# A change to a kernel

A Trainium2 kernel in Tile for eight cores. Each change is traced through the code before it is run; then its result is given, and at the end why.

## The inputs

From the reference program:

~~~python
D_MODEL = 1024
BATCH = 1
SEQ = 1024
DEPTH = 2
GRID_W = 64
CTX_LEN = 256
N_MIXERS = 2
N_LRU_LAYERS = (DEPTH + 1) // 2
N_ATTN_LAYERS = DEPTH // 2
LRU_WIDTH = D_MODEL
LRU_BLOCKS = 8
LRU_BLOCK_W = LRU_WIDTH // LRU_BLOCKS
CONV_W = 4
LRU_C = 8.0
HEAD_DIM = 128
N_HEADS = D_MODEL // HEAD_DIM
N_KV_HEADS = 2
GROUP = N_HEADS // N_KV_HEADS
WINDOW = 128
QBLOCK = 128
QKV_WIDTH = (N_HEADS + 2 * N_KV_HEADS) * HEAD_DIM
ROPE_BASE = 10000.0
N_EXPERTS = 16
EXPERT_FF = 1024
CAPACITY_FACTOR = 2
NORM_EPS = 1e-6
NEG_INF = -1e30
kernel_name = "hybrid_rglru_swa_ecmoe_diffusion"
_drawn_inputs = setup_float32
def setup_float32(seed: int = 0) -> dict:
    key = jax.random.key(0)
    ks = jax.random.split(key, 24)
    f32 = jnp.float32
    nrm = lambda k, shape, s: jax.random.normal(k, shape, f32) * s
    u = jax.random.uniform(ks[12], (N_LRU_LAYERS, 2, LRU_WIDTH), f32, minval=0.9, maxval=0.999)
    p = u ** (1.0 / LRU_C)
    lru_lambda = jnp.log(p) - jnp.log1p(-p)
    return {
        "x": nrm(ks[0], (BATCH, SEQ, D_MODEL), 1.0),
        "c": nrm(ks[1], (BATCH, D_MODEL), 1.0),
        "ctx": nrm(ks[2], (BATCH, CTX_LEN, D_MODEL), 1.0),
        "c_ctx": nrm(ks[3], (D_MODEL,), 1.0),
        "ada_w": nrm(ks[4], (DEPTH, D_MODEL, 6 * D_MODEL), 0.5 * D_MODEL ** -0.5),
        "ada_b": nrm(ks[5], (DEPTH, 6 * D_MODEL), 0.02),
        "norm1_g": 1.0 + nrm(ks[6], (DEPTH, D_MODEL), 0.02),
        "norm2_g": 1.0 + nrm(ks[7], (DEPTH, D_MODEL), 0.02),
        "lru_w_in": nrm(ks[8], (N_LRU_LAYERS, D_MODEL, 2 * LRU_WIDTH), D_MODEL ** -0.5),
        "lru_conv_w": nrm(ks[9], (N_LRU_LAYERS, CONV_W, LRU_WIDTH), CONV_W ** -0.5),
        "lru_conv_b": nrm(ks[10], (N_LRU_LAYERS, LRU_WIDTH), 0.02),
        "lru_gate_w": nrm(ks[11], (N_LRU_LAYERS, 2, LRU_BLOCKS, LRU_BLOCK_W, 2 * LRU_BLOCK_W), LRU_BLOCK_W ** -0.5),
        "lru_gate_b": nrm(ks[13], (N_LRU_LAYERS, 2, LRU_BLOCKS, 2 * LRU_BLOCK_W), 0.02),
        "lru_lambda": lru_lambda,
        "lru_w_out": nrm(ks[14], (N_LRU_LAYERS, LRU_WIDTH, D_MODEL), LRU_WIDTH ** -0.5),
        "attn_w_qkv": nrm(ks[15], (N_ATTN_LAYERS, D_MODEL, QKV_WIDTH), D_MODEL ** -0.5),
        "attn_sink": nrm(ks[16], (N_ATTN_LAYERS, N_HEADS), 0.5),
        "attn_w_o": nrm(ks[17], (N_ATTN_LAYERS, N_HEADS * HEAD_DIM, D_MODEL), (N_HEADS * HEAD_DIM) ** -0.5),
        "moe_router": nrm(ks[18], (DEPTH, D_MODEL, N_EXPERTS), D_MODEL ** -0.5),
        "moe_w_gate": nrm(ks[19], (DEPTH, N_EXPERTS, D_MODEL, EXPERT_FF), D_MODEL ** -0.5),
        "moe_w_up": nrm(ks[20], (DEPTH, N_EXPERTS, D_MODEL, EXPERT_FF), D_MODEL ** -0.5),
        "moe_w_down": nrm(ks[21], (DEPTH, N_EXPERTS, EXPERT_FF, D_MODEL), EXPERT_FF ** -0.5),
        "final_g": 1.0 + nrm(ks[22], (D_MODEL,), 0.02),
    }
def setup_float32(seed=0):
    import zlib
    import numpy as np
    out = dict(_drawn_inputs(seed))
    spreads = {}
    factors = {'norm1_g': 4.123, 'norm2_g': 7.689, 'lru_gate_b': 8.0, 'attn_sink': 8.0, 'final_g': 2.856}
    for name, (base, spread) in spreads.items():
        noise = np.random.default_rng([zlib.crc32(name.encode()), seed]).standard_normal(out[name].shape)
        drawn = base * np.exp(spread * noise) if base else spread * noise
        out[name] = __import__('jax').numpy.asarray(drawn.astype(out[name].dtype))
    for name, factor in factors.items():
        out[name] = (out[name] * factor).astype(out[name].dtype)
    return out
def setup_inputs():
    return {k: jnp.asarray(v).astype(jnp.bfloat16) for k, v in setup_float32(0).items()}
~~~

## The kernel

This version passes the check below. Parts that the changes do not touch are left out, as marked.

~~~python
import numpy as np
import ml_dtypes
from contextlib import ExitStack
from concourse import mybir
import concourse.bass as bass
BF = mybir.dt.bfloat16
FH = mybir.dt.float16
F32 = mybir.dt.float32
I32 = mybir.dt.int32
ALU = mybir.AluOpType
AF = mybir.ActivationFunctionType
AX = mybir.AxisListType
E8 = ("core_a", "core_b", "hbm")
GROUPS = [list(range(8))]
EPS = 1e-6
NA = 3
def input_shard_spec():
    return {
        "moe_w_gate": (None, E8, None, None),
        "moe_w_up": (None, E8, None, None),
        "moe_w_down": (None, E8, None, None),
        "lru_conv_w": (None, None, E8),
        "lru_conv_b": (None, E8),
        "lru_gate_w": (None, None, E8, None, None),
        "lru_gate_b": (None, None, E8, None),
        "lru_lambda": (None, None, E8),
    }
# ... lines 28 to 62 left out
def kernel(tc, ins, outs):
    nc = tc.nc
    V, S, T, Gp, SY = nc.vector, nc.scalar, nc.tensor, nc.gpsimd, nc.sync
    cst_np, cs_np, mask_np, sel_np, tk_np, cfh_np, id_np = _tables()
    cfh_d = nc.inline_tensor(cfh_np, name="cfh_tab")
# ... lines 68 to 76 left out
    SYNC = mybir.DependencyInfo(mybir.DependencyClass.Sync, mybir.DependencyReason.DATA)
    def after(later, earlier):
        tc.add_manual_dep(later.ins, earlier.ins.name, SYNC, reason="load order")
    def xchg(dst, src, repeat=None, rearrange=None):
        with tc.collective(replica_groups=GROUPS, shared_outs=[dst], sems=1) as cc:
            inc = cc.remote_dma_broadcast_einops(dst, src, remote_sem=cc.sems[0], repeat=repeat, rearrange=rearrange)
            cc.wait_inc(cc.sems[0], inc, acquire=[dst])
    def gather8(dst, src):
        xchg(dst, src, repeat="R p f -> S p R f")
    def a2a(dst, src):
        xchg(dst, src, rearrange="R p S f -> S p R f")
    es = ExitStack()
    cp = es.enter_context(tc.sbuf_pool(name="const", bufs=1))
    wp = es.enter_context(tc.sbuf_pool(name="wring", bufs=8))
    sp = es.enter_context(tc.sbuf_pool(name="small", bufs=3))
    ps = es.enter_context(tc.psum_pool(name="ps", bufs=4))
    ps2 = es.enter_context(tc.psum_pool(name="psw", bufs=2))
    def bank(dt=F32):
        return ps.tile([128, 512], F32, name="a") if dt == F32 else ps.tile([128, 1024], dt, name="at", tag="a")
    def bank2():
        return ps2.tile([128, 1024], F32, name="b")
    neghalf = cp.tile([128, 32], F32, name="neghalf")
    Gp.memset(neghalf[:], -0.5)
    def rstd_of(ms, n, np_=128):
        v = sp.tile([128, n], F32, name=f"rv{n}")
        V.tensor_scalar(v[0:np_], ms, 1.0 / 1024, EPS, op0=ALU.mult, op1=ALU.add)
        r = sp.tile([128, n], F32, name=f"rr{n}")
        Gp.tensor_tensor(r[0:np_], v[0:np_], neghalf[0:np_, 0:n], op=ALU.pow)
        return r
    man = tc.manual_schedule(engines={mybir.EngineType.PE, mybir.EngineType.Activation, mybir.EngineType.DVE, mybir.EngineType.Pool})
    man.__enter__()
    ident_t = cp.tile([128, 128], BF, name="ident")
    ident = ident_t[:]
    SY.dma_start(out=ident, in_=id_d[:, :])
    warm = cp.tile([128, 2], F32, name="warm")
    V.memset(warm[:], 0.0)
    S.activation(warm[:, 0:1], warm[:, 1:2], AF.Tanh)
    rows = cp.tile([36, 128], BF, name="rows")
# ... lines 115 to 119 left out
    rowsB = cp.tile([9, 128], BF, name="rowsB")
    rows2 = cp.tile([26, 128], BF, name="rows2")
    cst = cp.tile([128, 130], F32, name="cst")
    lp_stack = ExitStack()
    lp = lp_stack.enter_context(tc.sbuf_pool(name="lru", bufs=1))
    gt_ = lp_stack.enter_context(tc.sbuf_pool(name="lrut", bufs=2))
    slot = lambda: wp.tile([128, 4096], BF, name="w")
    sl0, sl1, sl2, sl3, sl4, sl5, sl6, sl7 = [slot() for _ in range(8)]
    kf8 = lambda v, f: v.rearrange("p (k f) -> p k f", f=f)
    def ada_load(t, l, off, width):
        SY.dma_start(out=t, in_=ins["ada_w"][l, :, bass.ds(pid * width + off, width)].rearrange("(k p) f -> p k f", p=128))
        return t
# ... lines 132 to 137 left out
    gwt = lp.tile([128, 2, 256], BF, name="gw")
    gw = gwt[:]
    for n_, i2 in enumerate((4, 0, 1, 2, 3)):
        if n_ == 1:
            SY.dma_start(out=w_in[:, :, 1, :], in_=ins["lru_w_in"][0, :, bass.ds(pid * 128 + 1024, 128)].rearrange("(k p) f -> p k f", p=128))
            late.append(SY.dma_start(out=rowsB[0:4, :], in_=ins["lru_conv_w"][0]))
            late.append(SY.dma_start(out=rowsB[4:5, :], in_=ins["lru_conv_b"][:, :]))
            late.append(SY.dma_start(out=rowsB[5:9, :], in_=ins["lru_gate_b"][0].rearrange("d o (g p) -> (d o g) p", p=128)))
        if n_ == 3:
            late.append(SY.dma_start(out=cst[:], in_=cst_d[:, :]))
        xk[i2] = kf8(xslot[i2], 1024)
        xld = SY.dma_start(out=xk[i2], in_=(xsrc[0][:, 2 * i2:2 * i2 + 2, :] if i2 < 4 else xsrc[1]))
        if n_:
            late.append(xld)
    SY.dma_start(out=gw, in_=ins["lru_gate_w"][0, :, 0].rearrange("d i j -> i d j"))
    SY.dma_start(out=w_in[:, :, 0, :], in_=ins["lru_w_in"][0, :, bass.ds(pid * 128, 128)].rearrange("(k p) f -> p k f", p=128))
# ... lines 154 to 163 left out
    sel = cp.tile([48, 2, 128], BF, name="sel")
    SY.dma_start(out=sel[:].rearrange("p e m -> p (e m)"), in_=sel_d[bass.ds(pid, 1), :, :].rearrange("o k m -> (o k) m"))
    tk = cp.tile([128, 2], I32, name="tk")
    SY.dma_start(out=tk[:], in_=tk_d[bass.ds(pid, 1), :, :].rearrange("o k m -> (o k) m"))
    chf = cp.tile([128, 640], FH, name="chf")
    SY.dma_start(out=chf[:], in_=cfh_d[:, :])
    csn = cp.tile([128, 256], F32, name="csn")
    SY.dma_start(out=csn[:], in_=cs_d[bass.ds(pid, 1), :, :].rearrange("o k m -> (o k) m"))
    msk = cp.tile([128, 640], BF, name="msk")
    SY.dma_start(out=msk[:], in_=mask_d[bass.ds(pid, 1), :, :].rearrange("o k m -> (o k) m"))
    snk_r = cp.tile([128, 8], BF, name="snk_r")
    SY.dma_start(out=snk_r[:], in_=ins["attn_sink"][:, :].to_broadcast([128, 8]))
    rbs = []
    for l in range(2):
        rb = cp.tile([128, 8, 16], BF, name=f"rb{l}")
# ... lines 179 to 181 left out
    def wload(src, h):
        t = wp.tile([128, 8, 512], BF, name="w")
        v = src.rearrange("(k p) f -> p k f", p=128)[:, :, h * 512:(h + 1) * 512]
        for q in range(2):
            loads.append(SY.dma_start(out=t[:, 4 * q:4 * q + 4, :], in_=v[:, 4 * q:4 * q + 4, :]))
        return t
    def wload2(src):
        return [wload(src, 0), wload(src, 1)]
    identf = cst[:, 0:128]
    onesf = cst[:, 128:129]
    onesb_t = cp.tile([128, 128], BF, name="onesb")
    onesb = onesb_t[:]
    V.memset(onesb, 1.0)
    uhl = [[lp.tile([128, 1027], FH, name=f"ul{q}") for q in range(2)], [lp.tile([128, 259], FH, name=f"uc{q}") for q in range(2)]]
# ... lines 196 to 199 left out
    def colsof(r, n, name):
        pt = bank(BF)
        T.transpose(pt[:, 0:n], r[:], ident[0:n, 0:n])
        c_ = cp.tile([128, n], F32, name=name)
        V.tensor_copy(c_[:], pt[:, 0:n])
        return c_
# ... lines 206 to 208 left out
    sth = cp.tile([128, 16], F32, name="sth")
    S.activation(sth[:], col[:, 0:16], AF.Tanh, scale=0.5)
    sf = cp.tile([128, 16], F32, name="sf")
    V.scalar_tensor_tensor(sf[:], sth[:], 1.0, col[:, 0:16], op0=ALU.add, op1=ALU.mult)
    sfv = sf[:].rearrange("p (s k) -> p k s", s=2)
    sT = cp.tile([128, 8, 4], FH, name="sT")
# ... lines 215 to 217 left out
    kc = cp.tile([128, 2], F32, name="kc")
    labs = sp.tile([128, 2], F32, name="labs")
    V.scalar_tensor_tensor(labs[:], lam, -1.0, lam, op0=ALU.mult, op1=ALU.min)
    le = sp.tile([128, 2], F32, name="le")
    S.activation(le[:], labs[:], AF.Exp)
    ll = sp.tile([128, 2], F32, name="ll")
    S.activation(ll[:], le[:], AF.Ln, bias=1.0)
    S.activation(warm[:, 0:1], warm[:, 1:2], AF.Tanh)
    lm = sp.tile([128, 2], F32, name="lm")
    V.tensor_scalar(lm[:], lam, 0.0, 4.0, op0=ALU.min, op1=ALU.mult)
    def ada_pe(w, nb, pt, o=0):
        for b in range(nb):
            for k in range(8):
                T.matmul(pt[:, 4 * (o + b):4 * (o + b) + 4], w[:, k, b * 128:(b + 1) * 128], sT[:, k, :], start=k == 0, stop=k == 7)
        return (pt[:, 4 * o:4 * (o + nb)].rearrange("p (b s) -> p b s", s=4),)
    def ada_ev(dst, pv, nb, bias):
        V.tensor_tensor(dst, pv[:, :, 0:2], bias.unsqueeze(2).to_broadcast([128, nb, 2]), op=ALU.add)
        return V.tensor_tensor(dst, dst, pv[:, :, 2:4], op=ALU.add)
    adA = cp.tile([128, 2, 2], F32, name="adA")
# ... lines 237 to 239 left out
    modA0 = cp.tile([128, 8, 4], F32, name="modA0")
# ... lines 241 to 243 left out
    av = [lp.tile([128, 1280], F32, name=f"av{d}") for d in range(2)]
    bv = [lp.tile([128, 1280], F32, name=f"bv{d}") for d in range(2)]
    hv = [lp.tile([128, 1280], F32, name=f"hv{d}") for d in range(2)]
    rsx = cp.tile([128, 10], F32, name="rsx")
    s1 = cp.tile([128, 8, 2], F32, name="s1")
    sh1h = cp.tile([128, 8, 4], FH, name="sh1h")
    ws1 = lp.tile([128, 4096], FH, name="ws1")
    ws = [t[:].bitcast(FH).rearrange("p (q s k f) -> p q s k f", q=2, s=2, k=8) for t in (sl7, ws1)]
    ub = cp.tile([128, 2, 2], F32, name="ub")
    xT = lp.tile([128, 8, 1280], BF, name="xT")
    rbc = lp.tile([128, 1280], F32, name="rbc")
    yv = lp.tile([128, 1280], F32, name="yv")
    xb = lp.tile([128, 1280], F32, name="xb")
    xbh = lp.tile([128, 1280], FH, name="xbh")
    xbl = lp.tile([128, 1280], FH, name="xbl")
    dg = lp.tile([128, 4, 128], BF, name="dg")
    hgb = cp.tile([128, 4], F32, name="hgb")
    CH = [(1024, 256, 1), (0, 512, 0), (512, 512, 0)]
    xtp = [None] * 10
    def x_T(i2):
        pt = ps2.tile([128, 2048], BF, name="bx", tag="b")
        for i in (0, 1):
            for k in range(8):
                T.transpose(pt[:, i * 1024 + k * 128:i * 1024 + (k + 1) * 128], xk[i2][:, i, k * 128:(k + 1) * 128], ident)
            xtp[2 * i2 + i] = pt[:, i * 1024:(i + 1) * 1024].rearrange("p (k t) -> p k t", k=8)
    def evac(i, e):
        if e is S:
            S.activation(xT[:, :, i * 128:(i + 1) * 128], xtp[i], AF.Copy)
        else:
            V.tensor_copy(xT[:, :, i * 128:(i + 1) * 128], xtp[i])
    def stat(i, e):
        xi = xk[i // 2][:, i % 2, :]
        jk = av[0 if e is S else 1][:].bitcast(BF)[:, 0:1024]
        if e is S:
            S.activation(jk, xi, AF.Square, accum_out=rsx[:, i:i + 1])
        else:
            V.scalar_tensor_tensor(jk, xi, 1.0, xi, op0=ALU.mult, op1=ALU.mult, accum_out=rsx[:, i:i + 1])
    def row_rstd(i0, n):
        return i0, n, rstd_of(rsx[:, i0:i0 + n], n)
    def row_bc(i0, n, r):
        pt = bank()
        for i in range(n):
            T.matmul(pt[:, i * 128:(i + 1) * 128], r[:, i:i + 1].to_broadcast([128, 128]), identf, start=True, stop=True)
        S.activation(rbc[:, i0 * 128:(i0 + n) * 128], pt[:, 0:n * 128], AF.Copy)
    tv = lambda tmp: tmp[:, 0:1024].rearrange("p (k f) -> p k f", k=8)
    def ws_tmp(hf, s, e, tmp):
        e.tensor_tensor(tv(tmp), w_in[:, :, hf, :], s1[:, :, s:s + 1].to_broadcast([128, 8, 128]), op=ALU.mult)
    def ws_hi(hf, s, tmp):
        S.activation(ws[hf][:, 0, s], tv(tmp), AF.Copy)
    def ws_lo(hf, s, e, tmp):
        e.tensor_tensor(ws[hf][:, 1, s], tv(tmp), ws[hf][:, 0, s], op=ALU.subtract)
    def mk_ub(hf):
        pt = bank()
        for k in range(8):
            T.matmul(pt[:, 0:4], w_in[:, k, hf, :], sh1h[:, k, :], start=k == 0, stop=k == 7)
        V.tensor_copy(ub[:, hf, :], pt[:, 0:2])
        V.tensor_tensor(ub[:, hf, :], ub[:, hf, :], pt[:, 2:4], op=ALU.add)
    def u_mm(ci, hf):
        o, n, s = CH[ci]
        pt = bank() if hf else bank2()
        for q in range(2):
            for k in range(8):
                T.matmul(pt[:, 0:n], ws[hf][:, q, s, k, :], xT[:, k, o:o + n], start=k == 0 and q == 0, stop=k == 7 and q == 1)
        return pt
    def u_ev(ci, pt):
        o, n, s = CH[ci]
        t = hv[0][:, o:o + n]
        V.tensor_tensor(t, pt[:, 0:n], rbc[:, o:o + n], op=ALU.mult)
        oo = 0 if s else o
        hi, lo = uhl[s][0][:, 1 + oo:1 + oo + n], uhl[s][1][:, 1 + oo:1 + oo + n]
        S.activation(hi, t, AF.Identity, bias=ub[:, 1, s:s + 1])
        V.scalar_tensor_tensor(lo, t, ub[:, 1, s:s + 1], hi, op0=ALU.add, op1=ALU.subtract)
    def conv(ci):
        o, n, s = CH[ci]
        pt = bank()
        oo = 0 if s else o
        for q in range(2):
            for k in range(4):
                T.matmul(pt[:, 0:n], dg[:, k, :], uhl[s][q][:, oo + k:oo + k + n], start=k == 0 and q == 0, stop=k == 3 and q == 1)
        S.activation(xbh[:, o:o + n], pt[:, 0:n], AF.Identity, bias=colB[:, 4:5])
        V.tensor_scalar(xb[:, o:o + n], pt[:, 0:n], colB[:, 4:5], None, op0=ALU.add)
        V.tensor_tensor(xbl[:, o:o + n], xb[:, o:o + n], xbh[:, o:o + n], op=ALU.subtract)
    gst = {}
    def gate_a(ci, d):
        o, n, s = CH[ci]
        pr, pi = bank(), bank()
        for g_, pp in ((0, pr), (1, pi)):
            T.matmul(pp[:, 0:n], gw[:, d, g_ * 128:(g_ + 1) * 128], xbh[:, o:o + n], start=True, stop=False)
            T.matmul(pp[:, 0:n], gw[:, d, g_ * 128:(g_ + 1) * 128], xbl[:, o:o + n], start=False, stop=True)
        thr = gt_.tile([128, 512], F32, name="thr")
        S.activation(thr[:, 0:n], pr[:, 0:n], AF.Tanh, scale=0.5, bias=hgb[:, 2 * d:2 * d + 1])
        a_ = av[d][:, o:o + n]
        S.activation(a_, thr[:, 0:n], AF.Exp, scale=kc[:, d:d + 1], bias=kc[:, d:d + 1])
        a2 = gt_.tile([128, 512], F32, name="a2")
        Gp.tensor_tensor(a2[:, 0:n], a_, a_, op=ALU.mult)
        tl = gt_.tile([128, 512], F32, name="tl")
        S.activation(tl[:, 0:n], thr[:, 0:n], AF.Tanh, scale=kc[:, d:d + 1], bias=kc[:, d:d + 1])
        thi = gt_.tile([128, 512], F32, name="thi")
        S.activation(thi[:, 0:n], pi[:, 0:n], AF.Tanh, scale=0.5, bias=hgb[:, 2 * d + 1:2 * d + 2])
        gst[ci, d] = a2, tl, thi
    def gate_b(ci, d):
        o, n, s = CH[ci]
        a2, tl, thi = gst[ci, d]
        V.scalar_tensor_tensor(hv[d][:, o:o + n], thi[:, 0:n], 1.0, xb[:, o:o + n], op0=ALU.add, op1=ALU.mult)
        V.scalar_tensor_tensor(bv[d][:, o:o + n], a2[:, 0:n], 1.0, tl[:, 0:n], op0=ALU.add, op1=ALU.mult)
    def y_ev(ci, pt):
        o, n, s = CH[ci]
        V.tensor_tensor(yv[:, o:o + n], pt[:, 0:n], rbc[:, o:o + n], op=ALU.mult)
    def sqrt_(ci, d):
        o, n, s = CH[ci]
        S.activation(bv[d][:, o:o + n], bv[d][:, o:o + n], AF.Sqrt, scale=-0.25)
    def scan(ci, d):
        o, n, s = CH[ci]
        sl = slice(o, o + n)
        V.tensor_tensor(bv[d][:, sl], bv[d][:, sl], hv[d][:, sl], op=ALU.mult)
        if d == 0:
            ini = 0.0 if s else (hv[0][:, 1279:1280] if o == 0 else hv[0][:, o - 1:o])
            V.tensor_tensor_scan(hv[0][:, sl], av[0][:, sl], bv[0][:, sl], ini, op0=ALU.mult, op1=ALU.add)
        else:
            ini = 0.0 if s else hv[1][:, o + n:o + n + 1]
            r_ = lambda t: t[:, sl][:, ::-1]
            V.tensor_tensor_scan(r_(hv[1]), r_(av[1]), r_(bv[1]), ini, op0=ALU.mult, op1=ALU.add)
    identh, swaph, onesh, itD, itA = (chf[:, 128 * i:128 * (i + 1)] for i in range(5))
    rbf = [cp.tile([128, 8, 16], F32, name=f"rbf{l}") for l in range(2)]
    xcur = cp.tile([128, 1024], F32, name="xcur")
    xcT = cp.tile([128, 8, 32], F32, name="xcT")
    cols = {}
    def prep_cols():
        mR = modR[:].rearrange("p r (b s) -> p r b s", s=2)
        for nm, boff, nb, first in (("sc2_0", 0, 4, 16), ("sh2_0", 0, 4, 8), ("g1_0", 0, 4, 0), ("g2_0", 0, 4, 24), ("sh1_1", 4, 2, 0),
                                    ("sc1_1", 4, 2, 8), ("g1_1", 6, 4, 0), ("sh2_1", 6, 4, 8), ("sc2_1", 6, 4, 16), ("g2_1", 6, 4, 24)):
            t = cp.tile([128, 8, 2], F32, name=nm)
            r0 = first // nb
            Gp.tensor_copy(t[:].rearrange("p (r b) s -> p r b s", b=nb), mR[:, r0:r0 + 8 // nb, boff:boff + nb, :])
            cols[nm] = t
    def scal(name, sc, g):
        t = cp.tile([128, 8, 2], F32, name=name)
        V.scalar_tensor_tensor(t[:], cols[sc][:], 1.0, g.unsqueeze(2).to_broadcast([128, 8, 2]), op0=ALU.add, op1=ALU.mult)
        return t
    def bc_parts(name, parts):
        gcol = cols[name][:, :, 0]
        hi = cp.tile([128, 8], FH, name="bhi_" + name)
        V.tensor_copy(hi[:], gcol)
        src = [hi]
        if parts == 2:
            lo = cp.tile([128, 8], FH, name="blo_" + name)
            V.tensor_tensor(lo[:], gcol, hi[:], op=ALU.subtract)
            src.append(lo)
        return src
    def bcast(name, src):
        pt = bank2()
        for k in range(8):
            for q, sq_ in enumerate(src):
                T.matmul(pt[:, k * 128:(k + 1) * 128], sq_[:, k:k + 1].to_broadcast([128, 128]), identh, start=q == 0, stop=q == len(src) - 1)
        t = cp.tile([128, 1024], F32 if len(src) == 2 else FH, name="bc_" + name)
        S.activation(t[:], pt[:], AF.Copy)
        return t
    def rconst(l, s):
        pt = bank()
        for k in range(8):
            T.matmul(pt[0:16, 16:17], rbf[l][:, k, :], cols[f"sh2_{l}"][:, k, s:s + 1], start=k == 0, stop=k == 7)
        r16 = sp.tile([16, 1], F32, name="r16")
        V.tensor_copy(r16[:], pt[0:16, 16:17])
        return r16
    def rconst_bc(r16, name):
        pt = bank()
        T.matmul(pt[:, 0:16], r16[:].to_broadcast([16, 128]), identf[0:16, 0:16], start=True, stop=True)
        c_ = cp.tile([128, 16], F32, name=name)
        V.tensor_copy(c_[:], pt[:, 0:16])
        return c_
    def rscale(l, s):
        t = cp.tile([128, 8, 16], F32, name=f"rs{l}{s}")
        Gp.tensor_tensor(t[:], rbf[l][:], s2[l][:, :, s:s + 1].to_broadcast([128, 8, 16]), op=ALU.mult)
        return t
    x_T(4)
    stat(8, S)
    stat(9, S)
    V.scalar_tensor_tensor(s1[:], A0[:, 8:16, :], 1.0, n1c(0).unsqueeze(2).to_broadcast([128, 8, 2]), op0=ALU.add, op1=ALU.mult)
    V.tensor_copy(sh1h[:, :, 0:2], A0[:, 0:8, :])
    V.tensor_tensor(sh1h[:, :, 2:4], A0[:, 0:8, :], sh1h[:, :, 0:2], op=ALU.subtract)
    ws_tmp(1, 1, V, bv[0])
    ws_hi(1, 1, bv[0])
    evac(8, V)
    evac(9, V)
    colB = colsof(rowsB, 9, "colB")
    for k in range(4):
        Gp.tensor_scalar(dg[:, k, :], ident, colB[:, k:k + 1], None, op0=ALU.mult)
    V.tensor_scalar(hgb[:], colB[:, 5:9], 0.5, None, op0=ALU.mult)
    mk_ub(1)
    rr = row_rstd(8, 2)
    ws_lo(1, 1, V, bv[0])
    ws_tmp(1, 0, V, bv[1])
    x_T(0)
    ux0 = u_mm(0, 1)
    evac(0, V)
    stat(0, S)
    ws_hi(1, 0, bv[1])
    evac(1, V)
    x_T(1)
    ws_lo(1, 0, V, bv[1])
    evac(2, V)
    evac(3, V)
    x_T(2)
    stat(1, S)
    stat(2, S)
    stat(3, S)
    row_bc(*rr)
    rr = row_rstd(0, 4)
    evac(4, V)
    evac(5, V)
    x_T(3)
    stat(4, S)
    stat(5, S)
    row_bc(*rr)
    stat(6, S)
    stat(7, S)
    u_ev(0, ux0)
    ux1 = u_mm(1, 1)
    evac(6, V)
    evac(7, V)
    rr = row_rstd(4, 4)
    ws_tmp(0, 1, Gp, bv[0])
    row_bc(*rr)
    conv(0)
    u_ev(1, ux1)
    ux2 = u_mm(2, 1)
    ws_tmp(0, 0, Gp, bv[1])
    gate_a(0, 0)
    gate_a(0, 1)
    ws_hi(0, 1, bv[0])
    ws_lo(0, 1, Gp, bv[0])
    u_ev(2, ux2)
    ws_hi(0, 0, bv[1])
    ws_lo(0, 0, Gp, bv[1])
    col2 = colsof(rows2, 26, "col2")
    mk_ub(0)
    adR = cp.tile([128, 10, 2], F32, name="adR")
    pta = bank()
    ada_todo = [ada_pe(w, nb, pta, o) + (o, nb) for (w, o, nb) in ((awB0, 0, 4), (awA1, 4, 2), (awB1, 6, 4))]
    conv(1)
    conv(2)
    gate_b(0, 0)
    gate_b(0, 1)
    for pv, o, nb in ada_todo:
        ada_ev(adR[:, o:o + nb, :], pv, nb, col2[:, o:o + nb])
    for l in range(2):
        Gp.tensor_copy(rbf[l][:], rbs[l][:])
    Gp.tensor_copy(xcur[:], xo_b)
    modR = cp.tile([128, 8, 20], F32, name="modR")
    gather8(modR[:], adR[:].rearrange("p b s -> p (b s)"))
    gate_a(1, 0)
    gate_a(2, 1)
    prep_cols()
    y0 = u_mm(0, 0)
    gate_b(1, 0)
    gate_b(2, 1)
    y_ev(0, y0)
    sqrt_(0, 0)
    sqrt_(0, 1)
    sqrt_(1, 0)
    sqrt_(2, 1)
    gate_a(2, 0)
    y2 = u_mm(2, 0)
    s2 = [scal(f"s2_{l}", f"sc2_{l}", n2c(l)) for l in range(2)]
    s1b = scal("s1b", "sc1_1", n1c(1))
    bsrc = [(nm, bc_parts(nm, 2 if nm == "g1_0" else 1)) for nm in ("g1_0", "g2_0", "g1_1", "g2_1")]
    scan(0, 0)
    scan(0, 1)
    scan(1, 0)
    gate_a(1, 1)
    y1 = u_mm(1, 0)
    scan(2, 1)
    gate_b(2, 0)
    y_ev(2, y2)
    gate_b(1, 1)
    rsc = [[rscale(0, 0), rscale(0, 1)], [rscale(1, 0)]]
    sqrt_(2, 0)
# ... lines 521 to 525 left out
    bcs = {nm: bcast(nm, src) for nm, src in bsrc[:2]}
    ptx = bank(BF)
    for k in range(8):
        T.transpose(ptx[:, k * 32:(k + 1) * 32], xc_b[:, k * 128:(k + 1) * 128], ident[0:32, 0:32])
    scan(2, 0)
    scan(1, 1)
    z = cp.tile([128, 8, 320], FH, name="z")
    zz = []
    for ci, n0 in ((0, 0), (2, 4), (1, 0)):
        o, n, s = CH[ci]
        t0, t1 = hv[0][:, o:o + n], hv[1][:, o:o + n]
        (V if ci == 1 else Gp).tensor_tensor(t0, t0, t1, op=ALU.add)
        V.tensor_tensor(t1, t0, yv[:, o:o + n], op=ALU.mult)
        if s:
            zz.append((t1.rearrange("p (r t) -> p r t", r=8), z[:, :, 256:288], z[:, :, 288:320]))
        else:
            zz.append((t1.rearrange("p (r t) -> p r t", r=4), z[:, n0:n0 + 4, 0:128], z[:, n0:n0 + 4, 128:256]))
        S.activation(zz[-1][1], zz[-1][0], AF.Copy)
        if len(zz) > 1:
            V.tensor_tensor(zz[-2][2], zz[-2][0], zz[-2][1], op=ALU.subtract)
    V.tensor_tensor(zz[-1][2], zz[-1][0], zz[-1][1], op=ALU.subtract)
    zr = cp.tile([128, 8, 320], FH, name="zr")
    S.activation(warm[:, 0:1], warm[:, 1:2], AF.Exp)
# ... lines 549 to 554 left out
    snk = cp.tile([128, 8], F32, name="snk")
    V.tensor_copy(snk[:], snk_r[:])
    w_out = wload2(ins["lru_w_out"][0])
    def addgate(src, bc, h, n=512):
        sl = slice(h * n, (h + 1) * n)
        t = mt.tile([128, 512], F32, name="gt")
        V.tensor_tensor(t[:, 0:n], src, bc[:, sl], op=ALU.mult)
        V.tensor_tensor(xcur[:, sl], t[:, 0:n], xcur[:, sl], op=ALU.add)
    def ctx_add(src, g):
        t = mt.tile([128, 8, 32], F32, name="ct", bufs=1)
        V.tensor_tensor(t[:], src, g.to_broadcast([128, 8, 32]), op=ALU.mult)
        V.tensor_tensor(xcT[:], t[:], xcT[:], op=ALU.add)
    def half_stats(h, ms, n=512):
        jk = mt.tile([128, 512], BF, name="jk2")
        S.activation(jk[:, 0:n], xcur[:, h * n:(h + 1) * n], AF.Square, accum_out=ms[:, h:h + 1])
    def rstd2(ms):
        t = sp.tile([128, 1], F32, name="mssum")
        V.reduce_sum(t[:], ms[:], axis=AX.X)
        return rstd_of(t[:], 1)
    def experts_early(l):
        we = {}
        for e, h in ((0, 0), (0, 1), (1, 0)):
            we["g", e, h] = wload(ins["moe_w_gate"][l, e], h)
            we["u", e, h] = wload(ins["moe_w_up"][l, e], h)
        return we
    def experts_late(l, we, gate):
        n = len(loads)
        we["g", 1, 1] = wload(ins["moe_w_gate"][l, 1], 1)
        we["u", 1, 1] = wload(ins["moe_w_up"][l, 1], 1)
        for h in range(2):
            for e in range(2):
                we["d", e, h] = wload(ins["moe_w_down"][l, e], h)
        for ld in loads[n:]:
            after(ld, gate)
    we0 = experts_early(0)
    def moe(l, we, proj_w, proj_lhs, proj_bc, ctx_norm):
        has_ctx = l == 0
        W = 160 if has_ctx else 128
        sh2 = cols[f"sh2_{l}"]
        bg2 = bcs[f"g2_{l}"]
        JA = 8 - NA
        XN = mp.tile([128, 8, 1024], FH, name="XN")
        R = mp.tile([128, 2, 1024], F32, name="R")
        xf = mp.tile([128, 1024], F32, name="xf", tag="Pw2")
        xg = mp.tile([128, 8, 2, W], FH, name=f"xg{l}")
        ms = sp.tile([128, 2], F32, name="msl")
        def lat_mm(h):
            pt = bank()
            for k in range(8):
                ls = proj_lhs(k)
                for q, l_ in enumerate(ls):
                    T.matmul(pt[:], l_, proj_w[h][:, k, :], start=k == 0 and q == 0, stop=k == 7 and q == len(ls) - 1)
            return pt
        def key_exp(np_, lp_, rstd, rc):
            lg = sp.tile([128, 16], F32, name="lg")
            V.scalar_tensor_tensor(lg[0:np_], lp_, rstd, rc, op0=ALU.mult, op1=ALU.add)
            mx = sp.tile([128, 1], F32, name="mx")
            V.reduce_max(mx[0:np_], lg[0:np_], axis=AX.X, negate=True)
            ex = sp.tile([128, 16], F32, name="ex")
            sm = sp.tile([128, 1], F32, name="sm")
            S.activation(ex[0:np_], lg[0:np_], AF.Exp, bias=mx[0:np_], accum_out=sm[0:np_])
            return ex, sm
        def key_make(np_, ex, sm, tkc, dst):
            V.reciprocal(sm[0:np_], sm[0:np_])
            ky = sp.tile([128, 16], F32, name="ky")
            V.tensor_scalar(ky[0:np_], ex[0:np_], sm[0:np_], 1e-30, op0=ALU.mult, op1=ALU.add)
            ki = sp.tile([128, 16], I32, name="ki")
            V.tensor_scalar(ki[0:np_], ky[0:np_].bitcast(I32), -1024, tkc, op0=ALU.bitwise_and, op1=ALU.bitwise_or)
            k3 = sp.tile([128, 48], BF, name="k3")
            kf_ = ki[0:np_].bitcast(F32)
            rem = sp.tile([128, 16], F32, name="krem")
# ... lines 626 to 638 left out
        if has_ctx:
            ptv = pcx[:, 0:512].rearrange("p (m t) -> p m t", m=8)
            cth = mt.tile([128, 8, 32], F32, name="cth", bufs=1)
# ... lines 642 to 644 left out
            sq = mt.tile([128, 8, 32], F32, name="sq", tag="ct", bufs=1)
# ... lines 646 to 654 left out
        if has_ctx:
            rsC = rstd_of(cps[0:32, 0:1], 1, 32)
            exC = key_exp(32, cps[0:32, 16:32], rsC[0:32], rcb[l][1][0:32])
            KCs = mp.tile([48, 32], BF, name="KCs")
# ... lines 659 to 679 left out
        if has_ctx:
            KTc = mp.tile([48, 8, 32], BF, name="KTc")
            gather8(KTc[:], KCs[:])
        exL = key_exp(128, lps[:, 0:16], rs[:], rcb[l][0][:])
        KTs = mp.tile([48, 128], BF, name="KTs")
        key_make(128, *exL, tk[:, 0:1], KTs[:])
        KT = mp.tile([48, 8, 128], BF, name="KT")
        gather8(KT[:], KTs[:])
        xn = mt.tile([128, 1024], FH, name="xn2", bufs=1)
        V.tensor_scalar(xn[:], xcur[:], rs[:], None, op0=ALU.mult)
        gather8(XN[:], xn[:])
        if has_ctx:
            xnc = mt.tile([32, 1024], FH, name="xnc", bufs=1)
            S.activation(xnc[:], xcp[0:32, :], AF.Copy, scale=rsC[0:32])
            XC = mp.tile([32, 8, 1024], FH, name="XC", tag="part")
# ... lines 695 to 702 left out
            kcc = mp.tile([128, 4], F32, name="kcc")
            V.tensor_copy(kcc[:], kp2[:, 0:4])
            Rc = mp.tile([128, 512], F32, name="Rc")
            S.activation(Rc[:], rpc[:], AF.Copy)
            Ccs = []
            for e in range(2):
                for j in range(2):
                    C = mt.tile([128, 256], BF, name="Cc", bufs=4)
                    V.tensor_scalar(C[:], Rc[:, e * 256:(e + 1) * 256], kcc[:, 2 * j + e:2 * j + e + 1], None, op0=ALU.is_lt)
                    Ccs.append(C)
        kcol = mp.tile([128, 16], F32, name="kcol")
# ... lines 714 to 716 left out
        Gm = mp.tile([128, 8, 2, 128], FH, name="Gm")
        Pw = mp.tile([128, 2, 1024], FH, name="Pw", tag="Pw2")
        JO = (0, 7, 1, 2, 6, 3, 4, 5)
        st = {}
        def keys_bc(e):
            rp = bank2()
            for h in range(2):
                T.matmul(rp[:, h * 512:(h + 1) * 512], sel[:, e, :], KT[:, 4 * h:4 * h + 4, :], start=True, stop=True)
            if e == 0:
                V.tensor_copy(kcol[:], kcp[:, 0:16])
                V.tensor_copy(R[:, e, 0:512], rp[:, 0:512])
            else:
                S.activation(R[:, e, 0:512], rp[:, 0:512], AF.Copy)
            S.activation(R[:, e, 512:1024], rp[:, 512:1024], AF.Copy)
            return rp
        def compare(e, rp):
            Cs = [None] * 8
            for j in JO:
                C = mt.tile([128, 1024], BF, name="C", bufs=8)
                Cs[j] = C
                kk = kcol[:, 2 * j + e:2 * j + e + 1]
                if j < JA:
                    V.tensor_scalar(C[:], R[:, e, :], kk, 2.0, op0=ALU.is_lt, op1=ALU.mult)
                else:
                    S.activation(C[:], rp[:], AF.Sign, scale=-1.0, bias=kk)
            st[e] = Cs
        def rank_mm(e):
            rkp = bank()
            for i in range(8):
                for jj, j in enumerate(JO):
                    T.matmul(rkp[:, i:i + 1], st[e][j][:, i * 128:(i + 1) * 128], onesb[:, 0:1], start=jj == 0, stop=jj == 7)
            rk = sp.tile([128, 8], F32, name="rk")
            V.tensor_copy(rk[:], rkp[:, 0:8])
            for i in range(8):
                V.tensor_scalar(Gm[:, i, e, :], itD if i < JA else itA, rk[:, i:i + 1], None, op0=ALU.is_equal)
# ... lines 752 to 766 left out
        def scatter_mat(e):
            gp_ = bank(FH)
            for j in range(8):
                T.transpose(gp_[:, j * 128:(j + 1) * 128], Gm[:, j, e, :], identh)
            V.tensor_tensor(Pw[:, e, :], gp_[:], R[:, e, :], op=ALU.mult)
        hT = [mp.tile([128, 8, W], FH, name=f"hT{l}{e}") for e in range(2)]
        def gate_up(e, f0):
            pg, pu = bank(), bank()
            for pp, nm in ((pg, "g"), (pu, "u")):
                w = we[nm, e, f0 // 4]
                for f in range(2):
                    fc = (f0 + f) % 4
                    for k in range(8):
                        T.matmul(pp[:, f * W:(f + 1) * W], w[:, k, fc * 128:(fc + 1) * 128], xg[:, k, e, :], start=k == 0, stop=k == 7)
            sg = mt.tile([128, 2 * W], FH, name=f"sg{l}")
            S.activation(sg[:], pg[:, 0:2 * W], AF.Silu)
            V.scalar_tensor_tensor(hT[e][:, f0:f0 + 2, :].rearrange("p f c -> p (f c)"), sg[:], 0.0625, pu[:, 0:2 * W], op0=ALU.mult, op1=ALU.mult)
# ... lines 784 to 787 left out
        if has_ctx:
            Pc = mp.tile([128, 2, 256], FH, name="Pc")
            Gc = mp.tile([32, 8, 2, 32], FH, name="Gc")
# ... lines 791 to 794 left out
            Pct = mt.tile([128, 512], FH, name="Pct", bufs=1)
# ... lines 796 to 807 left out
            xcm = mt.tile([128, 8, 64], F32, name="xcm", tag="xnc", bufs=1)
# ... lines 809 to 824 left out
        NP = 4
        PWd = 1024 // NP
        y = mp.tile([128, 2, 1024], FH, name="y", tag="Gm")
        recv_ = mp.tile([128, NP, 8, PWd], FH, name="recv", tag="XN")
        recv = [recv_[:, h] for h in range(NP)]
        parts = mp.tile([128, NP, 8, PWd], FH, name="part")
        if has_ctx:
            yc = mp.tile([128, 2, 1024], FH, name="yc")
        def down(h):
            sl = slice(h * PWd, (h + 1) * PWd)
            hw = slice(h % 2 * PWd, (h % 2 + 1) * PWd)
            pt = bank()
            for e in range(2):
                for f in range(8):
                    T.matmul(pt[:, e * PWd:(e + 1) * PWd], hT[e][:, f, 0:128], we["d", e, h // 2][:, f, hw], start=f == 0, stop=f == 7)
            S.activation(y[:, :, sl], pt[:].rearrange("p (e f) -> p e f", e=2), AF.Copy, scale=16.0)
            if has_ctx:
                ptc = bank()
                for e in range(2):
                    for f in range(8):
                        j = f % 4
                        T.matmul(ptc[32 * j:32 * j + 32, e * PWd:(e + 1) * PWd], hT[e][:, f, 128:160], we["d", e, h // 2][:, f, hw], start=f < 4, stop=f >= 4, tile_position=(0, 32 * j))
                V.tensor_scalar(yc[:, :, sl], ptc[:].rearrange("p (e f) -> p e f", e=2), 16.0, None, op0=ALU.mult)
        def combine(h):
            sl = slice(h * PWd, (h + 1) * PWd)
            for i in range(0, 8, 2):
                pt = bank()
                for i2 in range(2):
                    for e in range(2):
                        T.matmul(pt[:, i2 * PWd:(i2 + 1) * PWd], Pw[:, e, (i + i2) * 128:(i + i2 + 1) * 128], y[:, e, sl], start=e == 0, stop=e == 1)
                dst = parts[:, h, i:i + 2, :].rearrange("p i f -> p (i f)")
                if i % 4:
                    S.activation(dst, pt[:], AF.Copy)
                else:
                    V.tensor_copy(dst, pt[:])
            a2a(recv[h], parts[:, h])
        ms4 = sp.tile([128, NP], F32, name="msl4")
        def total(h):
            pt = bank()
            for r in range(8):
                T.matmul(pt[:, 0:PWd], identh, recv[h][:, r, :], start=r == 0, stop=r == 7)
            addgate(pt[:, 0:PWd], bg2, h, PWd)
        if has_ctx:
            down(0)
# ... lines 869 to 874 left out
            pc = mp.tile([128, 8, 256], FH, name="pc", tag="xg0")
# ... lines 876 to 881 left out
            rc_ = mp.tile([128, 8, 256], FH, name="rc_", tag="R")
            a2a(rc_[:], pc[:])
            total(0)
            half_stats(0, ms4, PWd)
            combine(3)
            for h in (1, 2):
                total(h)
                half_stats(h, ms4, PWd)
            pt = bank()
            for r in range(8):
# ... lines 892 to 894 left out
            total(3)
            half_stats(3, ms4, PWd)
            return rstd2(ms4)
        fgb = mp.tile([128, 1024], BF, name="fgb")
        SY.dma_start(out=fgb[:], in_=ins["final_g"][:].unsqueeze(0).to_broadcast([128, 1024]))
        ov = out0.rearrange("(r p) f -> p r f", p=128)
        fo = mt.tile([128, 1024], FH, name="fo", tag="xn2", bufs=1)
        fas = []
        def fin(h):
            total(h)
            sl = slice(h * PWd, (h + 1) * PWd)
            V.scalar_tensor_tensor(fo[:, sl], xcur[:, sl], 0.0625, fgb[:, sl], op0=ALU.mult, op1=ALU.mult)
            half_stats(h, ms4, PWd)
        def fsend(h):
            if h % 2 == 0:
                fas.append(wp.tile([128, 2, 8, PWd], FH, name="w"))
            gather8(fas[h // 2][:, h % 2], fo[:, h * PWd:(h + 1) * PWd])
        down(0)
        down(1)
        combine(0)
# ... lines 915 to 923 left out
        fin(2)
        fsend(2)
        fin(3)
        fsend(3)
        rs = rstd2(ms4)
        rs16 = sp.tile([128, 1], F32, name="rs16")
        V.tensor_scalar(rs16[:], rs[:], 16.0, None, op0=ALU.mult)
        rsa = mp.tile([128, 8, 1], F32, name="rsa")
        gather8(rsa[:], rs16[:])
        for h in range(NP):
            fb = mt.tile([128, 8, PWd], BF, name="fb")
            for r in range(8):
                src = fas[h // 2][:, h % 2, r, :]
                if r % 3 == 2:
                    S.activation(fb[:, r, :], src, AF.Copy, scale=rsa[:, r, :])
                else:
                    V.tensor_scalar(fb[:, r, :], src, rsa[:, r, :], None, op0=ALU.mult)
            SY.dma_start(out=ov[:, :, h * PWd:(h + 1) * PWd], in_=fb[:])
    lp_stack.close()
    hTa = cp.tile([128, 8, 160], FH, name="hTa")
    def ctx_norm1():
        sq = mt.tile([128, 8, 32], F32, name="sq", tag="ct", bufs=1)
# ... lines 946 to 952 left out
        xnc = mt.tile([128, 8, 32], F32, name="cth", bufs=1)
        V.tensor_tensor(xnc[:], xcT[:], cps[:, 0:32].unsqueeze(1).to_broadcast([128, 8, 32]), op=ALU.mult)
        V.tensor_tensor(xnc[:], xnc[:], s1b[:, :, 1:2].to_broadcast([128, 8, 32]), op=ALU.mult)
        V.tensor_tensor(hTa[:, :, 128:160], xnc[:], cols["sh1_1"][:, :, 1:2].to_broadcast([128, 8, 32]), op=ALU.add)
    m0 = ExitStack()
    mp = m0.enter_context(tc.sbuf_pool(name="moe0", bufs=1, reuse_waits="tile"))
    mt = m0.enter_context(tc.sbuf_pool(name="moet0", bufs=2, reuse_waits="tile"))
    rs = moe(0, we0, w_out, lambda k: (zr[:, k, 0:128], zr[:, k, 128:256]), bcs["g1_0"], ctx_norm1)
    m0.close()
    ap_stack = ExitStack()
    mt = ap_stack.enter_context(tc.sbuf_pool(name="attnm", bufs=2, reuse_waits="tile"))
    ap = ap_stack.enter_context(tc.sbuf_pool(name="attn", bufs=1, reuse_waits="tile"))
    at = ap_stack.enter_context(tc.sbuf_pool(name="attnt", bufs=2, reuse_waits="tile"))
    wkv = wload(ins["attn_w_qkv"][0][:, 1024:1536], 0)
    wq = wload2(ins["attn_w_qkv"][0][:, 0:1024])
# ... lines 968 to 970 left out
    KV = ap.tile([128, 10, 640], FH, name="KV")
    Gp.memset(KV[:, 0, :], 0.0)
    Gp.memset(KV[:, 9, :], 0.0)
    hT = hTa
    sh1 = cols["sh1_1"]
    xn = mt.tile([128, 1024], FH, name="xn2", bufs=1)
    pt = bank(FH)
    for h in range(2):
        V.tensor_scalar(xn[:, h * 512:(h + 1) * 512], xcur[:, h * 512:(h + 1) * 512], rs[:], None, op0=ALU.mult)
        for k in range(4 * h, 4 * h + 4):
            T.transpose(pt[:, k * 128:(k + 1) * 128], xn[:, k * 128:(k + 1) * 128], identh)
    for k in range(8):
        if k % 2:
            S.activation(hT[:, k, 0:128], pt[:, k * 128:(k + 1) * 128], AF.Identity, scale=s1b[:, k, 0:1], bias=sh1[:, k, 0:1])
        else:
            V.tensor_scalar(hT[:, k, 0:128], pt[:, k * 128:(k + 1) * 128], s1b[:, k, 0:1], sh1[:, k, 0:1], op0=ALU.mult, op1=ALU.add)
    kvs = ap.tile([128, 640], FH, name="kvs")
    kp = bank()
# ... lines 989 to 992 left out
    kb = at.tile([128, 2, 128], FH, name="kb")
    V.tensor_copy(kb[:], kpv[:, :, 0:128])
    S.activation(kvs[:, 512:576].rearrange("p (g t) -> p g t", g=2), kpv[:, :, 128:160], AF.Copy)
    vp = bank()
    for k in range(8):
        T.matmul(vp[:, 0:256], hT[:, k, 0:128], wkv[:, k, 256:512], start=k == 0, stop=k == 7)
    S.activation(kvs[:, 256:512], vp[:, 0:256], AF.Copy)
    vcp = bank()
    for g in range(2):
        for k in range(8):
            T.matmul(vcp[:, g * 32:(g + 1) * 32], wkv[:, k, 256 + g * 128:384 + g * 128], hT[:, k, 128:160], start=k == 0, stop=k == 7)
    S.activation(kvs[:, 576:640], vcp[:, 0:64], AF.Copy)
    cosT, sinT = csn[:, 0:128], csn[:, 128:256]
    def rope(dst, src, n):
        rp = bank()
        T.matmul(rp[:, 0:n * 128], swaph, src.rearrange("p h t -> p (h t)"), start=True, stop=True)
        t2 = at.tile([128, 4, 128], F32, name="rt2")
        V.tensor_tensor(t2[:, 0:n, :], src, cosT.unsqueeze(1).to_broadcast([128, n, 128]), op=ALU.mult)
        t1 = at.tile([128, 4, 128], F32, name="rt1")
        V.tensor_tensor(t1[:, 0:n, :], rp[:, 0:n * 128].rearrange("p (h t) -> p h t", h=n), sinT.unsqueeze(1).to_broadcast([128, n, 128]), op=ALU.mult)
        V.tensor_tensor(dst, t1[:, 0:n, :], t2[:, 0:n, :], op=ALU.add)
    rope(kvs[:, 0:256].rearrange("p (g t) -> p g t", g=2), kb[:], 2)
    gather8(KV[:, 1:9, :], kvs[:])
    qr = ap.tile([128, 8, 128], FH, name="qr")
    qbs = []
    for g in range(2):
# ... lines 1019 to 1022 left out
        qb = at.tile([128, 4, 128], FH, name="qb")
# ... lines 1024 to 1028 left out
    Kw = ap.tile([128, 2, 640], FH, name="Kw")
    Vw = ap.tile([128, 5, 256], FH, name="Vw")
# ... lines 1031 to 1036 left out
    vct = at.tile([128, 2, 256], FH, name="vct")
# ... lines 1038 to 1045 left out
    nmx = ap.tile([128, 8], F32, name="nmx")
    den = ap.tile([128, 8], F32, name="den")
    on = ap.tile([128, 8, 128], FH, name="on")
    def att_score(h):
        g = h // 4
        sps = bank2()
        for c in range(2):
            T.matmul(sps[:, c * 512:c * 512 + 320], qr[:, h, :], Kw[:, g, c * 320:(c + 1) * 320], start=True, stop=False)
            w = 320 if c == 0 else 64
            T.matmul(sps[:, c * 512:c * 512 + w], ident, msk[:, c * 320:c * 320 + w], start=False, stop=True)
        sv = sps[:].rearrange("p (c k) -> p c k", c=2)[:, :, 0:320]
        mx = sp.tile([128, 1], F32, name="amx")
        V.reduce_max(mx[:], sv, axis=AX.XY)
        V.tensor_scalar(nmx[:, h:h + 1], mx[:], snk[:, h:h + 1], -1.0, op0=ALU.max, op1=ALU.mult)
        P = at.tile([128, 640], FH, name="AP", bufs=3)
        S.activation(P[:].rearrange("p (c k) -> p c k", c=2), sv, AF.Exp, bias=nmx[:, h:h + 1], accum_out=den[:, h:h + 1])
        return P
    def att_out(h, P):
        g, hh = h // 4, h % 4
        if hh == 0:
            ops_[g] = bank()
        tp = bank(FH)
        for c in range(5):
            T.transpose(tp[:, c * 128:(c + 1) * 128], P[:, c * 128:(c + 1) * 128], identh)
        PT = at.tile([128, 5, 128], FH, name="PT")
        if hh % 2:
            V.tensor_copy(PT[:], tp[:, 0:640].rearrange("p (c q) -> p c q", c=5))
        else:
            S.activation(PT[:], tp[:, 0:640].rearrange("p (c q) -> p c q", c=5), AF.Copy)
        for c in range(5):
            T.matmul(ops_[g][:, hh * 128:(hh + 1) * 128], PT[:, c, :], Vw[:, c, g * 128:(g + 1) * 128], start=c == 0, stop=c == 4)
        if hh == 3:
            hs = slice(4 * g, 4 * g + 4)
            esk = sp.tile([128, 4], F32, name="esk")
            V.tensor_tensor(esk[:], snk[:, hs], nmx[:, hs], op=ALU.add)
            S.activation(esk[:], esk[:], AF.Exp)
            V.tensor_tensor(esk[:], esk[:], den[:, hs], op=ALU.add)
            V.reciprocal(esk[:], esk[:])
            V.tensor_tensor(on[:, hs, :], ops_[g][:].rearrange("p (h t) -> p h t", h=4), esk[:].unsqueeze(2).to_broadcast([128, 4, 128]), op=ALU.mult)
            tp = bank(FH)
            for j in range(4):
                T.transpose(tp[:, j * 128:(j + 1) * 128], on[:, 4 * g + j, :], identh)
            S.activation(oTc[:, hs, :], tp[:, 0:512].rearrange("p (h t) -> p h t", h=4), AF.Copy)
    oTc = cp.tile([128, 8, 128], FH, name="oTc", tag="z")
    hist = []
    for h in range(8):
        hist.append((h, att_score(h)))
        if h >= 2:
            att_out(*hist[h - 2])
    att_out(*hist[6])
    att_out(*hist[7])
    ap_stack.close()
    m1 = ExitStack()
    mp = m1.enter_context(tc.sbuf_pool(name="moe1", bufs=1, reuse_waits="tile"))
    mt = m1.enter_context(tc.sbuf_pool(name="moet1", bufs=2, reuse_waits="tile"))
    moe(1, we1, wo, lambda k: (oTc[:, k, :],), bcs["g1_1"], None)
    m1.close()
    man.__exit__(None, None, None)
    es.close()
~~~

## The check

Each version is built for the chip and then run in the instruction-level simulator with its race detector on. The run must end, and the outputs must be finite and agree with the reference within bounds. A version can fail by a data race, a semaphore race, a deadlock, NaN or inf, wrong values, a read of memory that it has not written, or a refusal by the build. The simulator fills memory that was never written with NaN and refuses most reads of bytes that still belong to an earlier tile. Tile gives a tile its slot at its first write; tiles of one tag take their slots in the order in which the code first writes them, while other ready work may be reordered; a deadlock over slots is found when the kernel is built.

## Change 1, to the kernel above

~~~diff
--- before.py
+++ after.py
@@ -103,7 +103,8 @@
         r = sp.tile([128, n], F32, name=f"rr{n}")
         Gp.tensor_tensor(r[0:np_], v[0:np_], neghalf[0:np_, 0:n], op=ALU.pow)
         return r
-    man = tc.manual_schedule(engines={mybir.EngineType.PE, mybir.EngineType.Activation, mybir.EngineType.DVE, mybir.EngineType.Pool})
+    MANUAL = {mybir.EngineType.PE, mybir.EngineType.Activation, mybir.EngineType.DVE, mybir.EngineType.Pool}
+    man = tc.manual_schedule(engines=MANUAL)
     man.__enter__()
     ident_t = cp.tile([128, 128], BF, name="ident")
     ident = ident_t[:]
@@ -457,33 +458,37 @@
     row_bc(*rr)
     stat(6, S)
     stat(7, S)
+    evac(6, V)
     u_ev(0, ux0)
     ux1 = u_mm(1, 1)
-    evac(6, V)
     evac(7, V)
     rr = row_rstd(4, 4)
     ws_tmp(0, 1, Gp, bv[0])
-    row_bc(*rr)
     conv(0)
     u_ev(1, ux1)
     ux2 = u_mm(2, 1)
-    ws_tmp(0, 0, Gp, bv[1])
+    row_bc(*rr)
     gate_a(0, 0)
+    u_ev(2, ux2)
+    conv(1)
+    conv(2)
     gate_a(0, 1)
     ws_hi(0, 1, bv[0])
     ws_lo(0, 1, Gp, bv[0])
-    u_ev(2, ux2)
+    gate_b(0, 0)
+    ws_tmp(0, 0, Gp, bv[1])
+    gate_a(1, 0)
     ws_hi(0, 0, bv[1])
     ws_lo(0, 0, Gp, bv[1])
+    gate_b(0, 1)
+    gate_a(2, 1)
     col2 = colsof(rows2, 26, "col2")
     mk_ub(0)
     adR = cp.tile([128, 10, 2], F32, name="adR")
     pta = bank()
     ada_todo = [ada_pe(w, nb, pta, o) + (o, nb) for (w, o, nb) in ((awB0, 0, 4), (awA1, 4, 2), (awB1, 6, 4))]
-    conv(1)
-    conv(2)
-    gate_b(0, 0)
-    gate_b(0, 1)
+    gate_b(1, 0)
+    gate_b(2, 1)
     for pv, o, nb in ada_todo:
         ada_ev(adR[:, o:o + nb, :], pv, nb, col2[:, o:o + nb])
     for l in range(2):
@@ -491,12 +496,8 @@
     Gp.tensor_copy(xcur[:], xo_b)
     modR = cp.tile([128, 8, 20], F32, name="modR")
     gather8(modR[:], adR[:].rearrange("p b s -> p (b s)"))
-    gate_a(1, 0)
-    gate_a(2, 1)
     prep_cols()
     y0 = u_mm(0, 0)
-    gate_b(1, 0)
-    gate_b(2, 1)
     y_ev(0, y0)
     sqrt_(0, 0)
     sqrt_(0, 1)
@@ -898,7 +899,7 @@
         fgb = mp.tile([128, 1024], BF, name="fgb")
         SY.dma_start(out=fgb[:], in_=ins["final_g"][:].unsqueeze(0).to_broadcast([128, 1024]))
         ov = out0.rearrange("(r p) f -> p r f", p=128)
-        fo = mt.tile([128, 1024], FH, name="fo", tag="xn2", bufs=1)
+        fo = mt.tile([128, 1026], FH, name="fo", tag="xn2", bufs=1)
         fas = []
         def fin(h):
             total(h)
@@ -906,9 +907,9 @@
             V.scalar_tensor_tensor(fo[:, sl], xcur[:, sl], 0.0625, fgb[:, sl], op0=ALU.mult, op1=ALU.mult)
             half_stats(h, ms4, PWd)
         def fsend(h):
-            if h % 2 == 0:
-                fas.append(wp.tile([128, 2, 8, PWd], FH, name="w"))
-            gather8(fas[h // 2][:, h % 2], fo[:, h * PWd:(h + 1) * PWd])
+            n = PWd + (2 if h == NP - 1 else 0)
+            fas.append(wp.tile([128, 8, n], FH, name="w"))
+            gather8(fas[h][:], fo[:, h * PWd:h * PWd + n])
         down(0)
         down(1)
         combine(0)
@@ -924,20 +925,20 @@
         fin(2)
         fsend(2)
         fin(3)
+        rs = rstd2(ms4)
+        V.tensor_scalar(fo[:, 1024:1025], rs[:], 16.0, None, op0=ALU.mult)
+        V.scalar_tensor_tensor(fo[:, 1025:1026], rs[:], 16.0, fo[:, 1024:1025], op0=ALU.mult, op1=ALU.subtract)
         fsend(3)
-        rs = rstd2(ms4)
-        rs16 = sp.tile([128, 1], F32, name="rs16")
-        V.tensor_scalar(rs16[:], rs[:], 16.0, None, op0=ALU.mult)
-        rsa = mp.tile([128, 8, 1], F32, name="rsa")
-        gather8(rsa[:], rs16[:])
+        rsa = mp.tile([128, 8], F32, name="rsa")
+        V.tensor_tensor(rsa[:], fas[3][:, :, PWd], fas[3][:, :, PWd + 1], op=ALU.add)
         for h in range(NP):
-            fb = mt.tile([128, 8, PWd], BF, name="fb")
+            fb = wp.tile([128, 8, PWd], BF, name="w")
             for r in range(8):
-                src = fas[h // 2][:, h % 2, r, :]
+                src = fas[h][:, r, 0:PWd]
                 if r % 3 == 2:
-                    S.activation(fb[:, r, :], src, AF.Copy, scale=rsa[:, r, :])
+                    S.activation(fb[:, r, :], src, AF.Copy, scale=rsa[:, r:r + 1])
                 else:
-                    V.tensor_scalar(fb[:, r, :], src, rsa[:, r, :], None, op0=ALU.mult)
+                    V.tensor_scalar(fb[:, r, :], src, rsa[:, r:r + 1], None, op0=ALU.mult)
             SY.dma_start(out=ov[:, :, h * PWd:(h + 1) * PWd], in_=fb[:])
     lp_stack.close()
     hTa = cp.tile([128, 8, 160], FH, name="hTa")
@@ -959,6 +960,7 @@
     mt = m0.enter_context(tc.sbuf_pool(name="moet0", bufs=2, reuse_waits="tile"))
     rs = moe(0, we0, w_out, lambda k: (zr[:, k, 0:128], zr[:, k, 128:256]), bcs["g1_0"], ctx_norm1)
     m0.close()
+    man.__exit__(None, None, None)
     ap_stack = ExitStack()
     mt = ap_stack.enter_context(tc.sbuf_pool(name="attnm", bufs=2, reuse_waits="tile"))
     ap = ap_stack.enter_context(tc.sbuf_pool(name="attn", bufs=1, reuse_waits="tile"))
@@ -1095,6 +1097,8 @@
     att_out(*hist[6])
     att_out(*hist[7])
     ap_stack.close()
+    man = tc.manual_schedule(engines=MANUAL)
+    man.__enter__()
     m1 = ExitStack()
     mp = m1.enter_context(tc.sbuf_pool(name="moe1", bufs=1, reuse_waits="tile"))
     mt = m1.enter_context(tc.sbuf_pool(name="moet1", bufs=2, reuse_waits="tile"))
~~~

### Trace

1. Hunks in order.
 - h1: the engine set is named `MANUAL`; same four engines.
 - h2: `evac(6, V)` goes ahead of `u_ev(0, ux0)`. `row_bc` for columns 512..1023, `u_ev(2, ux2)`, `conv(1)`, `conv(2)`, `ws_tmp(0, 0)`, `gate_a(1, 0)`, `gate_a(2, 1)` and four `gate_b` calls change place. Touched: PSUM tag `a` (4 slots), tags `thr`, `a2`, `tl`, `thi` (2 slots each), and `bv`, `hv`, `av`, `uhl`, `rbc`.
 - h3: the moved gate calls leave their old place.
 - h4: `fo` grows to 1026 columns in tag `xn2`.
 - h5: `fsend` takes one `w` tile per h, 258 columns per row for h=3.
 - h6: `rs` is computed before `fsend(3)` and travels as two fp16 columns; the `rsa` gather goes; `fb` moves to the `w` ring.
 - h7, h8: the manual schedule ends after `m0.close()` and restarts before `m1`.

2. Does anything in h2 read before its producer? `CH[1]` is columns 0..511 and `CH[2]` is 512..1023. `u_ev(1, ux1)` reads `rbc[0:512]`, written by the earlier `row_bc` of (0,4). `u_ev(2, ux2)` reads `rbc[512:1024]`; the moved `row_bc(*rr)` stands before it, and its `rr` comes from `row_rstd(4, 4)`, after `stat(7, S)`. `u_mm(2, 1)` reads xT tiles 4..7, and both `evac(6, V)` and `evac(7, V)` precede it.

3. The convolution has a halo. For ci=1, `uhl[s][q][:, oo + k:oo + k + n]` with k=3 reads columns 3..514. `u_ev(1)` writes 1..512 and `u_ev(2)` writes 513..1024, so chunk 2 must come first. It does: `u_ev(2, ux2)` now precedes `conv(1)`. For ci=2 the last read ends at 1026; that end column belongs to lines left out and not moved by the diff. `gate_a(1, 0)` and `gate_a(2, 1)` follow both convs, so `xbh`, `xbl` and `xb` are written.

4. Does an early `gate_b` overwrite the scratch in `bv`? `tv` uses `tmp[:, 0:1024]`. `gate_b(0, 0)` writes `bv[0][:, 1024:1280]`, disjoint from `ws_tmp(0, 1, Gp, bv[0])`. `gate_b(0, 1)` writes the same columns of `bv[1]`, disjoint from `ws_tmp(0, 0)`. `gate_b(1, 0)` does write `bv[0][:, 0:512]`, and `gate_b(2, 1)` writes `bv[1][:, 512:1024]`; both come after `ws_lo(0, 1, Gp, bv[0])` and `ws_lo(0, 0, Gp, bv[1])`. The scratch `hv[0]` columns of `u_ev` are read by the `lo` instruction before `gate_b(1, 0)` replaces them.

5. Slots of the gate tags, two each, under fixed engine order. First writes: (0,0), (0,1), then (1,0) needs (0,0) released. `gate_b(0, 0)` reads `a2`, `tl`, `thi` and stands before `gate_a(1, 0)`. Then (2,1) needs (0,1), released by `gate_b(0, 1)` just before. Later (2,0) needs (1,0), released by `gate_b(1, 0)`, and `gate_a(1, 1)` needs (2,1), released by `gate_b(2, 1)`. No request waits for a reader placed behind it.

6. PSUM tag `a`, four slots, live tiles in code order. At `ux1`: `ux0` was read by `u_ev(0)`, so one. `conv(0)`: two. `u_ev(1)` frees `ux1`; then `ux2`, and `row_bc` makes two; its S copy frees it. `gate_a(0, 0)` with `ux2` live: three. `u_ev(2)` frees `ux2`; each conv is read at once; later gates hold two. `pta` stays live until `ada_ev`, while only `gate_b`, which takes no bank, lies between. The peak is three of four, and every release precedes the request that might need it. Tag `b`: `x_T(3)` needs the slot of `x_T(1)`, freed by `evac(3, V)`.

7. Pool order is pow, `ws_tmp(0, 1)`, a2(0,0), a2(0,1), `ws_lo(0, 1)`, `ws_tmp(0, 0)`, a2(1,0), `ws_lo(0, 0)`, a2(2,1). `ws_lo(0, 1)` needs `ws_hi(0, 1)` on S, which stands before it and after gate (0,1). No cycle across queues.

8. `fo` bytes: 1026*2 = 2052 in tag `xn2`, where `xn` is 2048. Slots are sized to the largest tile of the tag, so the last two columns fit; removing `fb` from `mt` gives back 2*4096 bytes. `fas` is 8*256*2 = 4096 bytes, the last 8*258*2 = 4128, against 8192-byte `w` slots.

9. Does the `w` ring starve? The final weights before `fas` are g10, u10, g11, u11 and four `d` tiles. The gate/up tiles have their last reads in `gate_up`, and the `d` tiles in `down`. Four `fas` can take the gate/up slots and four `fb` the `d` slots, 8 of 8. Lines 915-923 are left out, so the exact places of `down(2)`, `down(3)` are unseen; `fin(2)` needs all of `down(2)` through `total`. `fb` comes after everything, and no `d` read follows it.

10. New columns. `V.tensor_scalar(fo[:, 1024:1025], rs[:], 16.0, ...)` writes the high part, and the next instruction writes rs*16 minus it; both precede `fsend(3)`, whose source is `fo[:, 768:1026]`. `fin(0..3)` writes 0..1023, so all 258 columns are written. `rs` needs `ms4[:, 3]`, written in `fin(3)` just before. The receive tile is [128, 8, 258] and filled for every rank; `fas[3][:, :, PWd]` and `PWd + 1` are [128, 8] views. Their fp32 sum restores about 22 bits. Operands are SBUF on V; `rsa[:, r:r + 1]` is a [128, 1] fp32 scalar, legal on V and S. The multiply by 0.0625 in `fo` is cancelled by 16 as before.

11. The removed gather took its own wait; the `rsa` add now depends on `acquire=[dst]` of `fsend(3)`. `fas[0..2]` each have their own collective and acquire.

12. h7: attention is now scheduled freely. Could slot order deadlock? Each tag's tiles are first written in code order. On the PSUM and `AP` tags the earliest unfinished instruction therefore needs only releases from still earlier ones: `ops_[g]` holds one `a` bank, `tp` another; `sps` has two slots; `AP` has three with `att_out` two heads behind. At head 3 `AP` needs head 0, consumed by `att_out` after head 2. On these tags it makes progress.

13. Could free order break PSUM sums? `vcp` has two groups in one bank: g=0 in columns 0..31, g=1 in 32..63, each with `start=k == 0`. The Trainium skill's PSUM page states that `first_mm` clears the bits of the whole bank in the quadrants written, so g=1's start inside g=0's chain would lose a partial sum. `wkv` arrives in two halves, so k=4 of g=0 may be unready while g=1, k=0 is ready. Tile tracks bank overlap, and two TensorE instructions in one bank get queue order; that keeps g=0 ahead. The same rule covers `ops_[g]` and the groups of `sps`, whose halves lie in different banks at column 512.

14. Re-entering the manual schedule repeats a call already used, with unscheduled work (`Gp.memset(neghalf[:], -0.5)`) standing outside it before. Parts of the attention are left out and are not guessed at. Reads across the boundary (`rs`, `oTc`, `xcur`) remain tracked data dependencies.

15. Weighing: the reordering keeps all producers ahead, three of four banks, and two of two gate slots. The riskiest new access is the interleaving of `vcp` groups in the free section, closed by the bank-order rule for TensorE; next is the read of `fas[3][:, :, PWd + 1]`, closed by the `fo[:, 1025:1026]` write before `fsend(3)`. The forecast is a pass, with residual doubt on the freed attention section.

Verdict before the run: it passes the check (chance of passing: 77 in 100).

### Result

The version passed the check.

## Why change 1 passed

A near version read memory that it had not written, or went out of bounds:

~~~text
concourse.bass_interp.WorkerFailure: Worker process crashed during simulation: 1 (exit code 1), 2 (exit code 1), 3 (exit code 1), 4 (exit code 1), 5 (exit code 1), 6 (exit code 1), 7 (exit code 1), 8 (exit code 1)
Worker 1 raised RuntimeError: Attempt to read data for sbuf tensor ul0_186 (id: 31) accessed memory that's partially uninitialized
(The other workers' errors are in this exception's `raised`, and on stderr.)
~~~

From that version to this one (the hunks that bear on the fault; one other is left out):

~~~diff
--- before.py
+++ after.py
@@ -469,7 +469,7 @@
     ux2 = u_mm(2, 1)
     row_bc(*rr)
+    gate_a(0, 0)
+    u_ev(2, ux2)
     conv(1)
-    u_ev(2, ux2)
-    gate_a(0, 0)
     conv(2)
     gate_a(0, 1)
~~~

The easiest place to break is the convolution halo. `conv(1)` runs chunk `(0, 512, 0)`; with k = 3 its slice `uhl[s][q][:, oo + k:oo + k + n]` covers columns 3..514. `u_ev(1, ux1)` writes only 1..512, because it stores at `1 + oo:1 + oo + n`. Columns 513 and 514 come from `u_ev(2, ux2)`, which writes 513..1024. The rule is in the code: the chunk to the right must be evacuated before the convolution of the chunk to the left. The passing version keeps it by placing `u_ev(2, ux2)` ahead of `conv(1)`.

The near version had `conv(1)` first. Its message says that a read of `ul0_186` met "partially uninitialized" memory. `ul0` is `uhl[0][0]`, the high half of the latent sequence. The message names no instruction; by the printed code the first read past column 512 is the k = 2 matmul of `conv(1)` on the high half, which reaches column 513. A dependency tracker cannot order a read behind a write that the program issues later.

One other differing hunk is not printed, so nothing is claimed about it here. The pass settles nothing about a chip.

The trace in hindsight. The forecast was right. Step 3 decided it: it counted 3..514 against 1..512 and found `u_ev(2, ux2)` ahead of `conv(1)`, which is exactly what the near version lacked.

One false count, also in step 3: "that end column" after "ends at 1026". `u_ev(2)` stops at 1024, so `conv(2)` reads two columns beyond it, 1025 and 1026. Their writer is in left-out lines, so that part was assumed; the passing run supports it.

Steps 9 and 14 also rested partly on left-out lines. The result shows no wrong sums in the simulated schedule, and proves no more.

To carry over. When calls of a chunked convolution are reordered, compute the columns read at the largest tap and check that the neighbouring chunk's evacuation writes them earlier in program order.
